# A change to a kernel

A Trainium2 kernel in Tile. Each change is traced through the code before it is run; then its result is given, and at the end why.

## The inputs

From the reference program:

~~~python
D_MODEL = 2048
BATCH = 1
SEQ = 256
DEPTH = 2
N_MIXERS = 2
N_A_LAYERS = (DEPTH + 1) // 2
N_B_LAYERS = DEPTH // 2
EPS = 1e-6
NEG = -1e30
A_HEAD_DIM = 128
A_HEADS_PER_GROUP = 4
A_PATTERNS = ((128, 1), (512, 4), (2048, 16))
A_N_GROUPS = len(A_PATTERNS)
A_HEADS = A_HEADS_PER_GROUP * A_N_GROUPS
A_QKV_W = A_HEADS * A_HEAD_DIM
A_OUT_W = A_HEADS_PER_GROUP * A_HEAD_DIM
QBLK = 128
CHUNK = 128
B_GROUPS = 12
B_GROUP_W = 128
B_W = B_GROUPS * B_GROUP_W
MEM_LEN = 256
MEM_HEADS = 4
MEM_HEAD_DIM = 128
MEM_W = MEM_HEADS * MEM_HEAD_DIM
A_IN = 3 * A_QKV_W + MEM_W
A_OUT_IN = A_OUT_W + MEM_W
B_IN = 2 * B_W + MEM_W
B_OUT_IN = B_W + MEM_W
FF = 5632
CONV_W = 3
kernel_name = "hybrid_dilated_sgu_memory_encoder"
_drawn_inputs = setup_inputs
def setup_inputs(seed: int = 0) -> dict:
    key = jax.random.key(seed)
    ks = jax.random.split(key, 20)
    def nrm(k, shape, scale):
        return jax.random.normal(k, shape, jnp.float32) * scale
    D = D_MODEL
    return {
        "x": nrm(ks[0], (BATCH, SEQ, D), 1.0),
        "mem": nrm(ks[1], (BATCH, MEM_LEN, D), 1.0),
        "mix_norm_g": 1.0 + nrm(ks[2], (DEPTH, D), 0.02),
        "ffn_norm_g": 1.0 + nrm(ks[3], (DEPTH, D), 0.02),
        "mem_norm_g": 1.0 + nrm(ks[4], (DEPTH, D), 0.02),
        "w_mem_kv": nrm(ks[5], (DEPTH, D, 2 * MEM_W), D ** -0.5),
        "a_w_in": nrm(ks[6], (N_A_LAYERS, D, A_IN), D ** -0.5),
        "a_w_out": nrm(ks[7], (N_A_LAYERS, A_OUT_IN, D), A_OUT_IN ** -0.5),
        "b_w_in": nrm(ks[8], (N_B_LAYERS, D, B_IN), D ** -0.5),
        "b_v_norm_g": 1.0 + nrm(ks[9], (N_B_LAYERS, B_W), 0.02),
        "b_w_s": nrm(ks[10], (N_B_LAYERS, B_GROUPS, CHUNK, CHUNK), CHUNK ** -0.5),
        "b_s_bias": 1.0 + nrm(ks[11], (N_B_LAYERS, B_GROUPS, CHUNK), 0.02),
        "b_w_out": nrm(ks[12], (N_B_LAYERS, B_OUT_IN, D), B_OUT_IN ** -0.5),
        "ffn_w_up": nrm(ks[13], (DEPTH, D, 2 * FF), D ** -0.5),
        "ffn_conv_w": nrm(ks[14], (DEPTH, CONV_W, 2 * FF), CONV_W ** -0.5),
        "ffn_conv_b": nrm(ks[15], (DEPTH, 2 * FF), 0.02),
        "ffn_w_down": nrm(ks[16], (DEPTH, FF, D), FF ** -0.5),
        "final_norm_g": 1.0 + nrm(ks[17], (D,), 0.02),
    }
def setup_inputs(seed=0):
    import zlib
    import numpy as np
    out = dict(_drawn_inputs(seed))
    spreads = {}
    factors = {'mix_norm_g': 3.373,
     'mem_norm_g': 8.0,
     'b_v_norm_g': 27.246,
     'b_s_bias': 29.713,
     'final_norm_g': 7.958,
     'ffn_norm_g': 8.0,
     'ffn_conv_b': 8.0}
    for name, (base, spread) in spreads.items():
        noise = np.random.default_rng([zlib.crc32(name.encode()), seed]).standard_normal(out[name].shape)
        drawn = base * np.exp(spread * noise) if base else spread * noise
        out[name] = jnp.asarray(drawn.astype(out[name].dtype))
    for name, factor in factors.items():
        out[name] = (out[name] * factor).astype(out[name].dtype)
    return out
~~~

## The kernel

This version passes the check below. Parts that the changes do not touch are left out, as marked.

~~~python
from contextlib import ExitStack
from functools import partial
import concourse.bass as bass
import concourse.tile as tile
from concourse import mybir
from concourse._compat import with_exitstack
from concourse.masks import make_identity
F16 = mybir.dt.float16
F32 = mybir.dt.float32
I32 = mybir.dt.int32
AF = mybir.ActivationFunctionType
ALU = mybir.AluOpType
AX = mybir.AxisListType
P = 128
T = 256
D = 2048
KD = D // P
# ... lines 18 to 24 stand in the diff
NG = 3
BG = 12
E_SCALE = 128 ** -0.5
SLOPES = [2.0 ** (-8.0 * (i + 1) / 12) for i in range(12)]
DILATION = (1, 4, 16)
SIDE = (64, 64, 64)
SW = 64.0
S_CAT = (1.0, 0.25)
S_ACT = 0.125
# ... lines 34 to 39 stand in the diff
@with_exitstack
def trunk(ctx: ExitStack, tc: tile.TileContext, xT, memT, par, w, wsT, sbias, out):
    nc = tc.nc
# ... lines 43 to 59 stand in the diff
    km = pool.tile([P, NH, 2 * T], F16, name="km")
    vm = pool.tile([P, 2, 2, FG], F16, name="vm")
    qm = pool.tile([P, NH, 2 * T], F16, name="qm")
    pending = []
    fine = [0]
# ... lines 65 to 78 stand in the diff
            f = slice(n * KC * FG // loads, (n + 1) * KC * FG // loads)
            nc.sync.dma_start(out=raw[:, f], in_=src[:, f])
        for n in range(pieces):
# ... lines 82 to 113 stand in the diff
                for k in range(KC):
                    kk = c * KC + k
                    ah = act[:, kk, t * P:(t + 1) * P]
                    al = act[:, kk, T + t * P:T + (t + 1) * P]
                    PE.matmul(ps[t], ah, hi[:, k, :], start=(kk == 0), stop=False)
                    PE.matmul(ps[t], ah, lo[:, k, :], start=False, stop=False)
# ... lines 120 to 139 stand in the diff
        S.activation(s, mean, AF.Sqrt)
        V.reciprocal(dst, s)
        V.tensor_tensor(q, dst, dst, op=ALU.mult)
        V.scalar_tensor_tensor(q, q, -0.5, mean, op0=ALU.mult, op1=ALU.mult)
        V.scalar_tensor_tensor(dst, q, 1.5, dst, op0=ALU.add, op1=ALU.mult)
# ... lines 145 to 165 stand in the diff
                S.activation(self.sum4, src, AF.Square)
                return
            sq = mp.tile([P, KC, T], F32, name="sq4")
            S.activation(sq, src, AF.Square)
            V.tensor_tensor(self.sum4, self.sum4, sq, op=ALU.add)
            if c == KD // KC - 1:
                V.tensor_tensor(self.sum4[:, :2, :], self.sum4[:, :2, :], self.sum4[:, 2:, :], op=ALU.add)
                self.part, self.last = self.sum4[:, 0, :], [self.sum4[:, 1, :]]
        def rstd(self, r_tok, idle=False):
            if idle:
                keep_clock(WARM[1])
            ps = misc.tile([P, FG], F32, name="misc")
            parts = [self.part] + self.last
            for i, sq in enumerate(parts):
                for t in range(2):
                    PE.matmul(ps[:, t:t + 1], sq[:, t * P:(t + 1) * P], ones[:, :1], start=(i == t == 0), stop=(i == len(parts) - 1 and t == 1))
            if idle:
                keep_clock(WARM[2])
            mean = tmp.tile([P, 2], F32, name="mean")
            V.tensor_scalar(mean, ps[:, :2], 1.0 / D, EPS, op0=ALU.mult, op1=ALU.add)
            rsqrt(r_tok, mean, 2)
    def over_partitions(r_tok):
        dg = tmp.tile([P, 2, P], F32, name="dg", bufs=1)
        V.tensor_scalar(dg[:, 0, :], ident, r_tok[:, 0:1], None, op0=ALU.mult)
        S.activation(dg[:, 1, :], ident, AF.Copy, scale=r_tok[:, 1:2])
# ... lines 191 to 197 stand in the diff
        if idle:
            keep_clock(WARM[3])
        for k in range(KD):
            h = tmp.tile([P, T], F32, name="h")
            o, i, s = h, src[:, k, :], r
            if halves:
                o = h.rearrange("p (a t) -> p a t", a=2)
# ... lines 205 to 215 stand in the diff
    def products(out, pairs):
        pairs = [(a[i], b[j]) for a, b in pairs for i, j in ((0, 0), (0, 1), (1, 0))]
        for n, (a, b) in enumerate(pairs):
            PE.matmul(out, a, b, start=(n == 0), stop=(n == len(pairs) - 1))
    def softmax(dst, s, scale, n):
        m = tmp.tile([P, n], F32, name=f"sm_m{n}")
        l = tmp.tile([P, n], F32, name=f"sm_l{n}")
        r = tmp.tile([P, n], F32, name=f"sm_r{n}")
        e = s
        if n > 1:
            e = at[-1].tile([P, FG], F32, name="s").rearrange("p (n f) -> p n f", n=n)
        V.tensor_reduce(m, s, axis=AX.X, op=ALU.max)
# ... lines 228 to 236 left out
        ps = misc.tile([P, FG], F32, name="misc").bitcast(F16).rearrange("p (b t) -> p b t", b=8)
# ... lines 238 to 241 left out
    def mem_attention(cat, k0, scale):
        pf, pT = {}, {}
        def scores(h):
            ps = misc.tile([P, FG], F32, name="misc")
            for t in range(2):
                q = [qm[:, h, i * T + t * P:i * T + (t + 1) * P] for i in range(2)]
                k = [km[:, h, i * T:(i + 1) * T] for i in range(2)]
                products(ps[:, t * T:(t + 1) * T], [(q, k)])
            pf[h] = at[-1].tile([P, 2, 2, T], F16, name="pf")
            softmax(pf[h], ps.rearrange("p (t s) -> p t s", t=2), E_SCALE / (S_QKV * S_QKV), 2)
        def turn(h):
            pT[h] = transposed([pf[h][:, i, t, m * P:(m + 1) * P] for i in range(2) for m in range(2) for t in range(2)])
        def values(h):
            po = misc.tile([P, FG], F32, name="misc")
            products(po[:, :T], [([vm[:, m, i, h * P:(h + 1) * P] for i in range(2)],
                                  [pT[h][:, i * 4 + m * 2:i * 4 + m * 2 + 2, :].rearrange("p a t -> p (a t)")
                                   for i in range(2)]) for m in range(2)])
# ... lines 259 to 306 stand in the diff
            cat = mp.tile([P, 2 * NH, 2 * T], F16, name="cat")
            v = mp.tile([P, 2, 2, NH * NG * P], F16, name="v")
# ... lines 309 to 316 stand in the diff
                V.tensor_scalar(dist, dist, float(-T), None, op0=ALU.add)
                S.activation(dist, dist, AF.Abs)
                V.tensor_scalar(near, dist, float(SIDE[0]), NEG, op0=ALU.is_gt, op1=ALU.mult)
                for g in (1, 2):
                    V.tensor_scalar(dj, di[:, 1, :], DILATION[g] - 1, None, op0=ALU.bitwise_and)
                    V.tensor_scalar(comb[:, g - 1, :], dj, 0.0, NEG, op0=ALU.is_gt, op1=ALU.mult)
            def v_out(g):
                def f(t, ps):
                    c = slice(g * FG, (g + 1) * FG)
                    split_n(v[:, t, 0, c], v[:, t, 1, c], ps, S_QKV / SW)
# ... lines 327 to 347 stand in the diff
                                       (slice(4, 6), slice(1, 3), near[:, 1:3, :], 0)):
                        V.scalar_tensor_tensor(bias[h][:, o, :], dist[:, d, :], -SLOPES[g * NH + h], z,
                                               op0=ALU.mult, op1=ALU.add)
                ps = misc.tile([P, FG], F32, name="misc")
                b = 0
                while b < 4:
                    g, a = cols[t][b]
                    n = 2 if g == 0 else 1
                    q = [qk[h][:, g, i * T + t * P:i * T + (t + 1) * P] for i in range(2)]
                    k = [qk[h][:, NG + g, i * T + a * P:i * T + (a + n) * P] for i in range(2)]
                    products(ps[:, b * P:(b + n) * P], [(q, k)])
                    b += n
                s = mt.tile([P, FG], F32, name="s").unsqueeze(1)
                V.scalar_tensor_tensor(s[:, 0, :], ps, E_SCALE / (S_QKV * S_QKV),
                                       bias[h][:, 2 - 2 * t:6 - 2 * t, :].rearrange("p b t -> p (b t)"),
                                       op0=ALU.mult, op1=ALU.add)
                pf[h, t] = mt.tile([P, 2, 1, FG], F16, name="pf")
                softmax(pf[h, t], s, 1.0, 1)
            def turn(h, t):
                pT[h, t] = transposed([pf[h, t][:, i, 0, b * P:(b + 1) * P] for i in range(2) for b in range(4)])
            def values(h, t):
                if t == 0:
                    po[h] = misc.tile([P, FG], F32, name="misc")
                products(po[h][:, t * P:(t + 1) * P],
                         [([v[:, a, i, (h * NG + g) * P:(h * NG + g + 1) * P] for i in range(2)],
                           [pT[h, t][:, i * 4 + b, :] for i in range(2)]) for b, (g, a) in enumerate(cols[t])])
# ... lines 374 to 397 stand in the diff
            nc.sync.dma_start(out=ws, in_=wsT.rearrange("p g q -> p (g q)"))
            nc.sync.dma_start(out=sb, in_=sbias)
            split_n(wss[:, 0, :], wss[:, 1, :], ws, SW)
            V.tensor_scalar(bv, prm[:, C_BV:C_BV + BG], 1.0 / (SW * S_QKV), None, op0=ALU.mult)
            def v_out(g):
# ... lines 403 to 417 stand in the diff
                rsqrt(rs, ss, 2)
                V.tensor_scalar(rs, rs, S_QKV, None, op0=ALU.mult)
                for c in range(3):
# ... lines 421 to 495 stand in the diff
    norm_split(xs, x, C_FFN + KD, squares, idle=True)
    squares = Squares()
    ffn(1, squares)
    r_tok = tmp.tile([P, 2], F32, name="r_tok")
    squares.rstd(r_tok, True)
    r = over_partitions(r_tok)
    k = 0
    for n in (1, 3, 4, 4, 4):
        V.tensor_tensor(x[:, k:k + n, :], x[:, k:k + n, :], r.unsqueeze(1).to_broadcast([P, n, T]), op=ALU.mult)
        nc.sync.dma_start(out=out[:, k:k + n, :], in_=x[:, k:k + n, :])
        k += n
def kernel(**inputs):
    import numpy as np
    import concourse.bacc as bacc
    from concourse.bass_utils import run_bass_kernel_spmd as run
    a = {k: np.asarray(v) for k, v in inputs.items()}
    def blocks(m, kc=KC):
        k, f = m.shape
        fw = KC * FG // kc
        return np.ascontiguousarray(m.reshape(k // (kc * P), kc, P, f // fw, fw).transpose(3, 0, 2, 1, 4))
    def cols(v):
        return v.reshape(-1, P).T
    def rows_t(m):
# ... lines 519 to 541 stand in the diff
    par += [cols(a["final_norm_g"]), cols(a["b_v_norm_g"][0])]
    par += [cols(a["ffn_conv_w"][i][q]) for i in range(2) for q in range(3)]
    par += [cols(a["ffn_conv_b"][i]) for i in range(2)]
    arrays["par"] = np.ascontiguousarray(np.concatenate(par, axis=1))
    arrays["wsT"] = np.ascontiguousarray(a["b_w_s"][0].transpose(2, 0, 1))
    arrays["sbias"] = np.ascontiguousarray(np.broadcast_to(a["b_s_bias"][0][None], (P, BG, P)))
    nc = bacc.Bacc("TRN2", target_bir_lowering=False, num_devices=1)
    ap = {n: nc.dram_tensor(n, v.shape, mybir.dt.from_np(v.dtype), kind="ExternalInput").ap()
          for n, v in arrays.items()}
    out = nc.dram_tensor("outT", (P, KD, T), F32, kind="ExternalOutput").ap()
# ... lines 552 to 557 left out
~~~

## The check

Each version is built for the chip and then run in the instruction-level simulator with its race detector on. The run must end, and the outputs must be finite and agree with the reference within bounds. A version can fail by a data race, a semaphore race, a deadlock, NaN or inf, wrong values, a read of memory that it has not written, or a refusal by the build. The simulator fills memory that was never written with NaN and refuses most reads of bytes that still belong to an earlier tile. Tile gives a tile its slot at its first write; tiles of one tag take their slots in the order in which the code first writes them, while other ready work may be reordered; a deadlock over slots is found when the kernel is built. The race detector takes semaphore waits and drains, with what follows from them, as order. Queue order serves between TensorE's matmuls and transposes, except in the row-tile case below; on another engine it does not order a compute instruction's write after an earlier compute instruction's read, whatever the distance. It also counts as data races, when nothing orders them, two engines on one PSUM bank and 32-partition quadrant, reads included; two matmuls from different row tiles of one tiling mode into one bank and quadrant; and two Pool instructions in which different Q7 cores both read or both write the same 16 partitions, the cores being counted from each operand's start partition. A wait on an engine's compute instruction covers its earlier compute instructions. Most reads of SBUF or PSUM bytes last written under another tensor's name are refused, padding included.

## Change 1, to the kernel above

~~~diff
--- before.py
+++ after.py
@@ -18,7 +18,9 @@
 FF = 5632
 FT = FF // P
 KC = 4
+KB = 8
 FG = 512
+PW = 2 * P
 EPS = 1e-6
 NEG = -1e30
 NH = 4
@@ -34,6 +36,10 @@
 S_QKV = 16.0
 S_P = 16384.0
 PIECES, FINE = 2, 8
+CX = 4096.0
+UP_FORM = (False, True)
+IN_FORM = (False, True)
+DOWN_K = 32
 WARM = (36, 32, 36, 24)
 C_MEM, C_MIX, C_FFN, C_FIN, C_BV, C_CW, C_CB = 0, 32, 64, 96, 112, 124, 124 + 528
 C_ALL = C_CB + 176
@@ -43,17 +49,19 @@
     V, S, PE = nc.vector, nc.scalar, nc.tensor
     pool = ctx.enter_context(tc.tile_pool(name="pool", bufs=1))
     wraw = ctx.enter_context(tc.tile_pool(name="wraw", bufs=3))
-    wsp = ctx.enter_context(tc.tile_pool(name="wsp", bufs=4))
+    wsp = ctx.enter_context(tc.tile_pool(name="wsp", bufs=3))
+    wsum = ctx.enter_context(tc.tile_pool(name="wsum", bufs=2))
     tmp = ctx.enter_context(tc.tile_pool(name="tmp", bufs=2))
-    acc = ctx.enter_context(tc.tile_pool(name="acc", bufs=5, space=bass.MemoryType.PSUM))
+    acc = ctx.enter_context(tc.tile_pool(name="acc", bufs=3, space=bass.MemoryType.PSUM))
+    accb = ctx.enter_context(tc.tile_pool(name="accb", bufs=2, space=bass.MemoryType.PSUM))
     misc = ctx.enter_context(tc.tile_pool(name="misc", bufs=3, space=bass.MemoryType.PSUM))
     x = pool.tile([P, KD, T], F32, name="x")
     xs = pool.tile([P, KD, 2 * T], F16, name="xs")
+    xu = pool.tile([P, KD, 2 * T], F16, name="xu")
     prm = pool.tile([P, C_ALL], F32, name="prm")
     ident = pool.tile([P, P], F32, name="ident")
     ident16 = pool.tile([P, P], F16, name="ident16")
     ones = pool.tile([P, P], F32, name="ones")
-    busy = pool.tile([P, P], F16, name="busy")
     rm = pool.tile([P, 2], F32, name="rm")
     rmb = pool.tile([P, T], F32, name="rmb")
     ms = pool.tile([P, KD, 2 * T], F16, name="ms")
@@ -65,14 +73,14 @@
     def step():
         if pending:
             pending.pop(0)()
-    def block(name, g, c, kc=KC, loads=1, beside=None):
+    def block_n(name, g, c, loads=1, beside=None):
         step()
         pieces = FINE if fine[0] > 0 else PIECES
         fine[0] -= 1
         raw = wraw.tile([P, KC * FG], F32, name="raw")
-        src = w[name][g, c].rearrange("p k f -> p (k f)")
         hi = wsp.tile([P, KC * FG], F16, name="whi")
         lo = wsp.tile([P, KC * FG], F16, name="wlo")
+        src = w[name][g, c].rearrange("p k f -> p (k f)")
         for n in range(loads):
             if beside is not None:
                 beside(n)
@@ -82,32 +90,109 @@
             f = slice(n * KC * FG // pieces, (n + 1) * KC * FG // pieces)
             S.activation(hi[:, f], raw[:, f], AF.Copy, scale=SW)
             V.scalar_tensor_tensor(lo[:, f], raw[:, f], SW, hi[:, f], op0=ALU.mult, op1=ALU.subtract)
-        return hi.rearrange("p (k f) -> p k f", k=kc), lo.rearrange("p (k f) -> p k f", k=kc)
-    def project_t(name, g, act, nk, evac, kc=KC, before=None, loads=1, beside=None):
-        nj = KC * FG // kc // P
-        ps = [acc.tile([P, 2 * T], F32, name="acc") for _ in range(nj)]
-        for c in range(nk // kc):
+        return hi.rearrange("p (k f) -> p k f", k=KC), lo.rearrange("p (k f) -> p k f", k=KC)
+    def block_t(name, g, k0, kc, form):
+        step()
+        pieces = FINE if fine[0] > 0 else PIECES
+        fine[0] -= 1
+        raw = wraw.tile([P, KC * FG], F32, name="raw")
+        hi = wsp.tile([P, KC * FG], F16, name="whi")
+        lo = wsp.tile([P, KC * FG], F16, name="wlo")
+        n = 2 * kc * P
+        src = w[name][g, k0 * P * PW:(k0 + kc) * P * PW].rearrange("(p x) -> p x", p=P)
+        rows = [z[:, :n].rearrange("p (j f) -> p j f", j=2) for z in (raw, hi, lo)]
+        nc.sync.dma_start(out=raw[:, :n], in_=src)
+        tiles = [z[:, :n].rearrange("p (j k f) -> p j k f", j=2, k=kc) for z in (hi, lo)]
+        if not form:
+            for i in range(pieces):
+                f = slice(i * kc * P // pieces, (i + 1) * kc * P // pieces)
+                r, h, l = (z[:, :, f] for z in rows)
+                S.activation(h, r, AF.Copy, scale=SW)
+                V.scalar_tensor_tensor(l, r, SW, h, op0=ALU.mult, op1=ALU.subtract)
+            return tiles
+        r, h, l = rows
+        s2 = wsum.tile([P, KB * P], F16, name="ws2")
+        s41 = wsum.tile([P, KC * FG], F16, name="ws41")
+        S.activation(hi[:, :n], raw[:, :n], AF.Copy, scale=SW)
+        S.activation(raw[:, :n], raw[:, :n], AF.Copy, scale=SW * CX)
+        V.scalar_tensor_tensor(l[:, 0, :], h[:, 0, :], -CX, r[:, 0, :], op0=ALU.mult, op1=ALU.add)
+        V.scalar_tensor_tensor(l[:, 1, :], h[:, 1, :], -1.0 - CX, r[:, 1, :], op0=ALU.mult, op1=ALU.add)
+        V.tensor_tensor(s2[:, :n // 2], l[:, 1, :], l[:, 0, :], op=ALU.subtract)
+        V.tensor_tensor(s41[:, :n].rearrange("p (j f) -> p j f", j=2), h,
+                        s2[:, :n // 2].unsqueeze(1).to_broadcast([P, 2, n // 2]), op=ALU.add)
+        return tiles + [s2[:, :n // 2].rearrange("p (k f) -> p k f", k=kc),
+                        s41[:, :n].rearrange("p (j k f) -> p j k f", j=2, k=kc)]
+    def project_t(name, g, act, nk, evac, sums=None, form=0, before=None, kb=KB):
+        a = acc.tile([P, FG], F32, name="acc")
+        b = accb.tile([P, FG], F32, name="accb") if form else None
+        done = [0, 0]
+        blocks = [(k0, min(kb, nk - k0)) for k0 in range(0, nk, kb)]
+        last = [blocks[-1][0] + blocks[-1][1], min(form, nk)]
+        def mm(bank, at, n, weights, moving, stop=False):
+            PE.matmul((a, b)[bank][:, at:at + n], weights, moving, start=done[bank] == 0, stop=stop)
+            done[bank] = 1
+        for c, (k0, kc) in enumerate(blocks):
             if before is not None:
                 before(c)
-            hi, lo = block(name, g, c, kc, *((loads, beside) if c == 0 else ()))
-            for j in range(nj):
-                if 2 * j == nj:
+            parts = block_t(name, g, k0, kc, k0 < form)
+            hi, lo = parts[:2]
+            end = k0 + kc == nk
+            if k0 < form:
+                s2, s41 = parts[2:]
+                for k in range(kc):
+                    mm(0, 0, T, hi[:, 0, k, :], act(k0 + k)[:, :T])
+                    mm(0, 0, P, hi[:, 0, k, :], act(k0 + k)[:, T:T + P])
+                step()
+                for k in range(kc):
+                    mm(0, T, T, hi[:, 1, k, :], act(k0 + k)[:, :T])
+                    mm(0, T, P, hi[:, 1, k, :], sums(k0 + k)[:, 3 * P:])
+                stop = k0 + kc == last[1]
+                for k in range(kc):
+                    mm(1, 0, P, lo[:, 0, k, :], act(k0 + k)[:, :P])
+                for k in range(kc):
+                    mm(1, P, P, lo[:, 1, k, :], sums(k0 + k)[:, 2 * P:3 * P])
+                for k in range(kc):
+                    mm(1, 3 * P, P, s2[:, k, :], sums(k0 + k)[:, P:2 * P])
+                for k in range(kc):
+                    mm(1, 2 * P, P, s41[:, 1, k, :], sums(k0 + k)[:, :P], stop=stop and k == kc - 1)
+                for k in range(kc):
+                    mm(0, P, P, s41[:, 0, k, :], act(k0 + k)[:, T + P:], stop=end and k == kc - 1)
+                continue
+            for j in range(2):
+                if j == 1:
                     step()
-                f = slice(j * P, (j + 1) * P)
-                for k in range(kc):
-                    kk = c * kc + k
-                    PE.matmul(ps[j], hi[:, k, f], act[:, kk, :], start=(kk == 0), stop=False)
-                for k in range(kc):
-                    kk = c * kc + k
-                    PE.matmul(ps[j][:, T:], lo[:, k, f], act[:, kk, :T], start=False, stop=(kk == nk - 1))
-        for j in range(nj):
-            evac(j, ps[j])
-    def project_n(name, g, act, nk, evac, before=None):
+                for k in range(kc):
+                    mm(0, j * T, T, hi[:, j, k, :], act(k0 + k)[:, :T])
+                    mm(0, j * T, T, hi[:, j, k, :], act(k0 + k)[:, T:])
+                for k in range(kc):
+                    mm(0, j * T, T, lo[:, j, k, :], act(k0 + k)[:, :T], stop=end and j == 1 and k == kc - 1)
+        if not form:
+            evac(g, a.rearrange("p (j t) -> p j t", j=2))
+            return
+        r = tmp.tile([P, FG], F32, name="wr", bufs=1)
+        q = tmp.tile([P, 3 * P], F32, name="wq", bufs=1)
+        S.activation(r[:, :P], b[:, :P], AF.Copy, scale=1.0 / CX)
+        S.activation(q, b[:, P:], AF.Copy, scale=1.0 / CX)
+        v = q[:, 2 * P:]
+        V.tensor_tensor(v, v, r[:, :P], op=ALU.add)
+        V.tensor_tensor(r[:, P:3 * P].rearrange("p (a t) -> p a t", a=2), q[:, :2 * P].rearrange("p (a t) -> p a t", a=2),
+                        v.unsqueeze(1).to_broadcast([P, 2, P]), op=ALU.add)
+        V.tensor_tensor(r[:, 3 * P:], r[:, P:2 * P], q[:, P:2 * P], op=ALU.add)
+        V.tensor_tensor(r, a, r, op=ALU.add)
+        evac(g, r.rearrange("p (j t) -> p j t", j=2))
+    def form_sums(d, a):
+        a1, a2, l1, l2 = (a[:, :, i * P:(i + 1) * P] for i in range(4))
+        s1, s2, s3, s4 = (d[:, :, i * P:(i + 1) * P] for i in range(4))
+        V.scalar_tensor_tensor(s1, l2, CX, a2, op0=ALU.mult, op1=ALU.add)
+        V.tensor_tensor(s2, a1, s1, op=ALU.subtract)
+        V.tensor_tensor(s3, a2, a1, op=ALU.subtract)
+        V.scalar_tensor_tensor(s4, s2, 1.0 / CX, l1, op0=ALU.mult, op1=ALU.add)
+    def project_n(name, g, act, nk, evac, before=None, loads=1, beside=None):
         ps = [acc.tile([P, FG], F32, name="acc") for _ in range(2)]
         for c in range(nk // KC):
             if before is not None:
                 before(c)
-            hi, lo = block(name, g, c)
+            hi, lo = block_n(name, g, c, *((loads, beside) if c == 0 else ()))
             for t in range(2):
                 if t == 1:
                     step()
@@ -120,20 +205,14 @@
                     PE.matmul(ps[t], al, hi[:, k, :], start=False, stop=(kk == nk - 1))
         for t in range(2):
             evac(t, ps[t])
-    def join(dst, ps):
-        b = tmp.tile([P, T], F32, name="jb")
-        S.activation(b, ps[:, T:], AF.Copy)
-        V.tensor_tensor(dst, ps[:, :T], b, op=ALU.add)
     def split(dst, src, scale):
         S.activation(dst[:, :, :T], src, AF.Copy, scale=scale)
-        V.scalar_tensor_tensor(dst[:, :, T:], src, scale, dst[:, :, :T], op0=ALU.mult, op1=ALU.subtract)
+        V.scalar_tensor_tensor(dst[:, :, T:2 * T], src, scale, dst[:, :, :T], op0=ALU.mult, op1=ALU.subtract)
     def split_n(hi, lo, src, scale):
         S.activation(hi, src, AF.Copy, scale=scale)
         V.scalar_tensor_tensor(lo, src, scale, hi, op0=ALU.mult, op1=ALU.subtract)
-    def join_split(dst, ps):
-        a = tmp.tile([P, T], F32, name="ja")
-        join(a, ps)
-        split_n(dst[:, :T], dst[:, T:], a, S_QKV / SW)
+    def split_pair(dst, src):
+        split_n(dst[:, :, :T], dst[:, :, T:], src, S_QKV / SW)
     def rsqrt(dst, mean, n):
         s = tmp.tile([P, n], F32, name=f"rq_s{n}", bufs=1)
         q = tmp.tile([P, n], F32, name=f"rq_q{n}", bufs=1)
@@ -145,21 +224,21 @@
     def keep_clock(n):
         ps = misc.tile([P, FG], F32, name="misc")
         for _ in range(n):
-            PE.matmul(ps[:, :P], busy, busy, start=True, stop=True)
+            PE.matmul(ps[:, :P], ident16, ident16, start=True, stop=True)
     class Squares:
-        def add(self, k, src):
-            if k == 0:
-                self.part = tmp.tile([P, T], F32, name="part", bufs=1)
-                self.last = [tmp.tile([P, T], F32, name="sqlast") for _ in range(2)]
-                S.activation(self.part, src, AF.Square)
-            elif k >= KD - 2:
-                S.activation(self.last[k - KD + 2], src, AF.Square)
+        def add(self, g, src):
+            if g == 0:
+                self.sum2 = tmp.tile([P, 2, T], F32, name="part", bufs=1)
+                S.activation(self.sum2, src, AF.Square)
             else:
-                sq = tmp.tile([P, T], F32, name="sq")
+                sq = tmp.tile([P, 2, T], F32, name="sq", bufs=1)
                 S.activation(sq, src, AF.Square)
-                V.tensor_tensor(self.part, self.part, sq, op=ALU.add)
-            if k == 4:
-                S.activation(tmp.tile([P, 1], F32, name="warm"), self.part[:, :1], AF.Sqrt)
+                if g == KD // 2 - 1:
+                    self.part, self.last = self.sum2[:, 0, :], [self.sum2[:, 1, :], sq[:, 0, :], sq[:, 1, :]]
+                else:
+                    V.tensor_tensor(self.sum2, self.sum2, sq, op=ALU.add)
+            if g == 2:
+                S.activation(tmp.tile([P, 1], F32, name="warm"), self.sum2[:, 0, :1], AF.Sqrt)
         def add_chunk(self, c, src, mp):
             if c == 0:
                 self.sum4 = mp.tile([P, KC, T], F32, name="sum4", bufs=2)
@@ -191,7 +270,7 @@
         ps = misc.tile([P, FG], F32, name="misc")
         PE.matmul(ps[:, :T], ones, dg.rearrange("p a t -> p (a t)"), start=True, stop=True)
         return ps[:, :T]
-    def norm_split(dst, src, col, squares, halves=False, idle=False):
+    def norm_split(dst, src, col, squares, halves=False, idle=False, sums=True):
         r_tok = tmp.tile([P, 2], F32, name="r_tok")
         squares.rstd(r_tok, idle)
         r = over_partitions(r_tok)
@@ -205,11 +284,12 @@
                 i, s = (z.rearrange("p (t a) -> p a t", a=2) for z in (i, s))
             V.scalar_tensor_tensor(o, i, prm[:, col + k:col + k + 1], s, op0=ALU.mult, op1=ALU.mult)
             split(dst[:, k:k + 1, :], h.unsqueeze(1), 1.0)
-    def k_out(j, ps):
-        a = tmp.tile([P, T], F32, name="ja")
-        join(a, ps)
-        V.tensor_tensor(a, a, rmb, op=ALU.mult)
-        split_n(km[:, j, :T], km[:, j, T:], a, 1.0)
+            if sums and k % 4 == 3:
+                form_sums(xu[:, k - 3:k + 1, :], dst[:, k - 3:k + 1, :])
+    def k_out(g, src):
+        a = tmp.tile([P, 2, T], F32, name="ja", bufs=1)
+        V.tensor_tensor(a, src, rmb.unsqueeze(1).to_broadcast([P, 2, T]), op=ALU.mult)
+        split_n(km[:, 2 * g:2 * g + 2, :T], km[:, 2 * g:2 * g + 2, T:], a, 1.0)
     def v_out(t, ps):
         split_n(vm[:, t, 0, :], vm[:, t, 1, :], ps, rm[:, t:t + 1])
     at = []
@@ -259,48 +339,53 @@
             split(cat[:, k0 + h:k0 + h + 1, :], po[:, :T].unsqueeze(1), scale / (S_QKV * S_P))
         s, t, v = ([partial(f, h) for h in range(NH)] for f in (scores, turn, values))
         return [s[0], s[1], t[0], s[2], v[0], t[1], s[3], v[1], t[2], v[2], t[3], v[3]]
-    def residual(name, act, nk, scale, squares, halves=False, last=False):
-        def add_out(g):
-            def f(j, ps):
-                xx = x[:, g * 4 + j, :]
-                o, a, b = xx, ps[:, :T], ps[:, T:]
-                if halves:
-                    o = xx.rearrange("p (t a) -> p a t", a=2)
-                    a, b = (z.rearrange("p (a t) -> p a t", a=2) for z in (a, b))
-                V.scalar_tensor_tensor(o, a, scale, o, op0=ALU.mult, op1=ALU.add)
-                V.scalar_tensor_tensor(o, b, scale, o, op0=ALU.mult, op1=ALU.add)
-                squares.add(g * 4 + j, xx)
-                if last:
-                    S.activation(xx, xx, AF.Copy, scale=prm[:, C_FIN + g * 4 + j:C_FIN + g * 4 + j + 1])
-            return f
-        for g in range(4):
-            project_t(name, g, act, nk, add_out(g))
+    def residual(name, act, nk, scale, squares, halves=False, last=False, sums=None, form=0):
+        def add_out(g, src):
+            xx = x[:, 2 * g:2 * g + 2, :]
+            if halves:
+                for j in range(2):
+                    o = xx[:, j, :].rearrange("p (t a) -> p a t", a=2)
+                    V.scalar_tensor_tensor(o, src[:, j, :].rearrange("p (a t) -> p a t", a=2), scale, o, op0=ALU.mult, op1=ALU.add)
+            else:
+                V.scalar_tensor_tensor(xx, src, scale, xx, op0=ALU.mult, op1=ALU.add)
+            squares.add(g, xx)
+            if last:
+                for j in range(2):
+                    k = 2 * g + j
+                    S.activation(x[:, k, :], x[:, k, :], AF.Copy, scale=prm[:, C_FIN + k:C_FIN + k + 1])
+        for g in range(KD // 2):
+            project_t(name, g, act, nk, add_out, sums, form if g > 0 else 0)
+    xact, xsum = lambda k: xs[:, k, :], lambda k: xu[:, k, :]
     def ffn(i, squares):
         with tc.tile_pool(name=f"ffn{i}", bufs=1) as fp, tc.tile_pool(name=f"fft{i}", bufs=2) as ft:
             act = fp.tile([P, FT, 2 * T], F16, name="act")
-            for g in range(FF // FG):
+            for g in range(FT // 2):
                 gate = {}
                 for half in range(2):
-                    o = ft.tile([P, 4, T], F32, name=f"conv{half}")
+                    o = ft.tile([P, 2, T], F32, name=f"conv{half}", bufs=2 - half)
+                    o0 = ft.tile([P, 2, T], F32, name="conv0t", bufs=1)
                     gate[half] = o
-                    def conv(j, ps, half=half, o=o, g=g):
-                        a = ft.tile([P, T], F32, name="a")
-                        join(a, ps)
-                        f = half * FT + g * 4 + j
-                        cw = C_CW + i * 264 + f
-                        tap = [prm[:, cw + q * 88:cw + q * 88 + 1] for q in range(3)]
-                        cb = prm[:, C_CB + i * 88 + f:C_CB + i * 88 + f + 1]
-                        S.activation(o[:, j, :], a, AF.Identity, bias=cb, scale=tap[1])
-                        V.scalar_tensor_tensor(o[:, j, 1:], a[:, :T - 1], tap[0], o[:, j, 1:],
-                                               op0=ALU.mult, op1=ALU.add)
-                        V.scalar_tensor_tensor(o[:, j, :T - 1], a[:, 1:], tap[2], o[:, j, :T - 1],
-                                               op0=ALU.mult, op1=ALU.add)
-                    project_t(f"up{i}", 2 * g + half, xs, KD, conv)
+                    def conv(q, src, half=half, o=o, o0=o0, g=g):
+                        for j in range(2):
+                            f = half * FT + g * 2 + j
+                            cw = C_CW + i * 264 + f
+                            tap = [prm[:, cw + z * 88:cw + z * 88 + 1] for z in range(3)]
+                            cb = prm[:, C_CB + i * 88 + f:C_CB + i * 88 + f + 1]
+                            S.activation(o[:, j, :], src[:, j, :], AF.Identity, bias=cb, scale=tap[1])
+                            S.activation(o0[:, j, :], src[:, j, :], AF.Copy, scale=tap[0])
+                            V.scalar_tensor_tensor(o[:, j, :T - 1], src[:, j, 1:], tap[2], o[:, j, :T - 1],
+                                                   op0=ALU.mult, op1=ALU.add)
+                    project_t(f"up{i}", 2 * g + half, xact, KD, conv, xsum, KD if UP_FORM[half] else 0)
+                    V.tensor_tensor(o[:, :, 1:], o[:, :, 1:], o0[:, :, :T - 1], op=ALU.add)
                     if half == 0:
                         S.activation(o, o, AF.Gelu)
                 V.tensor_tensor(gate[0], gate[0], gate[1], op=ALU.mult)
-                split(act[:, g * 4:(g + 1) * 4, :], gate[0], S_ACT)
-            residual(f"down{i}", act, FT, 1.0 / (SW * S_ACT), squares, last=i == 1)
+                split(act[:, g * 2:(g + 1) * 2, :], gate[0], S_ACT)
+            room = lambda k, n=KB: (xs, xu)[k // KD][:, k % KD:k % KD + n, :]
+            for k in range(0, DOWN_K, KB):
+                form_sums(room(k), act[:, k:k + KB, :])
+            residual(f"down{i}", lambda k: act[:, k, :], FT, 1.0 / (SW * S_ACT), squares, last=i == 1,
+                     sums=lambda k: room(k, 1)[:, 0, :], form=DOWN_K)
     def mixer_a(later):
         with tc.tile_pool(name="ma", bufs=1) as mp, tc.tile_pool(name="mat", bufs=2) as mt:
             at.append(mt)
@@ -309,8 +394,8 @@
             dist = mp.tile([P, 3, P], F32, name="dist")
             near = mp.tile([P, 3, P], F32, name="near")
             comb = mp.tile([P, 2, P], F32, name="comb")
-            di = mp.tile([P, 3, P], I32, name="di")
             def masks():
+                di = mt.tile([P, FG], F32, name="s").bitcast(I32)[:, :3 * P].rearrange("p (a t) -> p a t", a=3)
                 dj = mt.tile([P, FG], F32, name="s").bitcast(I32)[:, :P]
                 nc.gpsimd.iota(di, pattern=[[-1, 3], [-2, P]], base=T + 1, channel_multiplier=2)
                 V.tensor_copy(dist, di)
@@ -327,21 +412,18 @@
                 return f
             pending.extend(mem_attention(cat, 0, S_CAT[0]) + [masks] + later)
             for g in range(3):
-                project_n("ain", 1 + g, xs, KD, v_out(g))
+                project_n("ainv", g, xs, KD, v_out(g))
             qk, bias = {}, {}
-            def qk_out(g):
-                def f(j, ps):
-                    n = g * 4 + j
-                    h, r = divmod(n, 2 * NG)
-                    if r == 0:
-                        qk[h] = mt.tile([P, 2 * NG, 2 * T], F16, name="qk")
-                    join_split(qk[h][:, r, :], ps)
-                return f
+            def qk_out(g, src):
+                h, r = divmod(2 * (g - 2), 2 * NG)
+                if r == 0:
+                    qk[h] = mt.tile([P, 2 * NG, 2 * T], F16, name="qk")
+                split_pair(qk[h][:, r:r + 2, :], src)
             cols = (((1, 0), (2, 0), (0, 0), (0, 1)), ((0, 0), (0, 1), (1, 1), (2, 1)))
             pf, pT, po = {}, {}, {}
             def scores(h, t):
                 if t == 0:
-                    bias[h] = mt.tile([P, 6, P], F32, name="bias")
+                    bias[h] = mt.tile([P, 6, P], F32, name="bias", bufs=1)
                     for o, d, z, g in ((slice(0, 2), slice(0, 2), near[:, 0:2, :], 0),
                                        (slice(2, 3), slice(1, 2), comb[:, 0:1, :], 1),
                                        (slice(3, 4), slice(1, 2), comb[:, 1:2, :], 2),
@@ -374,24 +456,24 @@
                 if t == 1:
                     split(cat[:, NH + h:NH + h + 1, :], po[h][:, :T].unsqueeze(1), S_CAT[0] / (S_QKV * S_P))
             done = 0
-            for g in range(6):
-                project_t("ain", 4 + g, xs, KD, qk_out(g))
-                while done < NH and (done + 1) * 2 * NG <= (g + 1) * 4:
+            for g in range(2 * NH * NG // 2):
+                project_t("ain", 2 + g, xact, KD, qk_out, xsum, KD if IN_FORM[g % 2] else 0)
+                while done < NH and (done + 1) * 2 * NG <= (g + 1) * 2:
                     first, mid, end = ([partial(f, done, t) for t in range(2)] for f in (scores, turn, values))
                     wait = [] if done == NH - 1 else [lambda: None]
                     pending.extend(first[:1] + wait + first[1:] + wait + mid[:1] + wait + mid[1:] + end)
                     done += 1
             fine[0] = 8
-            project_t("kvk", 0, ms, KD, k_out, kc=8)
+            project_t("kvk", 0, mact, KD, k_out, kb=KC)
             squares = Squares()
-            residual("aout", cat, 2 * NH, 1.0 / (SW * S_CAT[0]), squares, halves=True)
+            residual("aout", lambda k: cat[:, k, :], 2 * NH, 1.0 / (SW * S_CAT[0]), squares, halves=True)
             return squares
     def mixer_b():
         with tc.tile_pool(name="mb", bufs=1) as mp:
             cat = mp.tile([P, BG + NH, 2 * T], F16, name="cat")
             v = mp.tile([P, 2, BG * P], F32, name="v")
-            vs = mp.tile([P, 2, 2, BG * P], F16, name="vs")
-            ws = mp.tile([P, BG * P], F32, name="ws")
+            vs = xu.rearrange("p k c -> p (k c)")[:, :4 * BG * P].rearrange("p (t i c) -> p t i c", t=2, i=2)
+            ws = wraw.tile([P, KC * FG], F32, name="raw")[:, :BG * P]
             wss = mp.tile([P, 2, BG * P], F16, name="wss")
             sb = mp.tile([P, BG, P], F32, name="sb")
             bv = mp.tile([P, BG], F32, name="bv")
@@ -403,15 +485,17 @@
                 def f(t, ps):
                     S.activation(v[:, t, g * FG:(g + 1) * FG], ps, AF.Gelu, scale=1.0 / SW)
                 return f
-            project_t("bin", 0, xs, KD, qm_out)
+            for g in range(2):
+                project_t("bin", g, xact, KD, qm_out)
             with tc.tile_pool(name="mbm", bufs=2) as mm:
                 at.append(mm)
                 pending.extend(mem_attention(cat, BG, S_CAT[1]))
                 for g in range(3):
-                    project_n("bin", 1 + g, xs, KD, v_out(g))
+                    project_n("binv", g, xs, KD, v_out(g))
             with tc.tile_pool(name="mbt", bufs=2) as mt:
                 ss = mt.tile([P, 2], F32, name="ss")
                 rs = mt.tile([P, 2], F32, name="rs")
+                ws = wraw.tile([P, KC * FG], F32, name="raw")[:, :BG * P]
                 for t in range(2):
                     S.activation(ws, v[:, t, :], AF.Square, accum_out=ss[:, t:t + 1])
                 V.tensor_scalar(ss, ss, 1.0 / (BG * P), EPS, op0=ALU.mult, op1=ALU.add)
@@ -421,75 +505,79 @@
                     for t in range(2):
                         f = slice(c * FG, (c + 1) * FG)
                         split_n(vs[:, t, 0, f], vs[:, t, 1, f], v[:, t, f], rs[:, t:t + 1])
-                for g in range(3):
-                    o = mt.tile([P, 4, T], F32, name="u")
-                    def u_out(j, ps, o=o, g=g):
-                        f = g * 4 + j
-                        a = mt.tile([P, T], F32, name="ua")
-                        join(a, ps)
-                        S.activation(o[:, j, :], a, AF.Gelu, scale=1.0 / SW)
+                for g in range(BG // 2):
+                    o = mt.tile([P, 2, T], F32, name="u")
+                    def u_out(z, src, o=o, g=g):
+                        S.activation(o, src, AF.Gelu, scale=1.0 / SW)
                         pm = misc.tile([P, FG], F32, name="misc")
-                        ff = slice(f * P, (f + 1) * P)
-                        for c in range(2):
-                            products(pm[:, c * P:(c + 1) * P], [([vs[:, c, i, ff] for i in range(2)], [wss[:, i, ff] for i in range(2)])])
-                        mx = mt.tile([P, 2, P], F32, name="mx")
-                        V.scalar_tensor_tensor(mx, pm[:, :T].rearrange("p (c t) -> p c t", c=2),
-                                               bv[:, f:f + 1],
-                                               sb[:, f:f + 1, :].to_broadcast([P, 2, P]), op0=ALU.mult, op1=ALU.add)
-                        V.tensor_tensor(o[:, j, :], o[:, j, :], mx.rearrange("p c t -> p (c t)"), op=ALU.mult)
-                    project_t("bin", 4 + g, xs, KD, u_out)
-                    split(cat[:, g * 4:(g + 1) * 4, :], o, S_CAT[1])
+                        for j in range(2):
+                            ff = slice((2 * g + j) * P, (2 * g + j + 1) * P)
+                            for c in range(2):
+                                products(pm[:, j * T + c * P:j * T + (c + 1) * P], [([vs[:, c, i, ff] for i in range(2)], [wss[:, i, ff] for i in range(2)])])
+                        mx = mt.tile([P, 2, T], F32, name="mx")
+                        for j in range(2):
+                            f = 2 * g + j
+                            V.scalar_tensor_tensor(mx[:, j, :].rearrange("p (c t) -> p c t", c=2), pm[:, j * T:(j + 1) * T].rearrange("p (c t) -> p c t", c=2),
+                                                   bv[:, f:f + 1],
+                                                   sb[:, f:f + 1, :].to_broadcast([P, 2, P]), op0=ALU.mult, op1=ALU.add)
+                        V.tensor_tensor(o, o, mx, op=ALU.mult)
+                    project_t("bin", 2 + g, xact, KD, u_out)
+                    split(cat[:, g * 2:(g + 1) * 2, :], o, S_CAT[1])
                 squares = Squares()
-                residual("bout", cat, BG + NH, 1.0 / (SW * S_CAT[1]), squares)
+                residual("bout", lambda k: cat[:, k, :], BG + NH, 1.0 / (SW * S_CAT[1]), squares)
                 return squares
     make_identity(nc, ident)
     V.tensor_copy(ident16, ident)
     V.memset(ones, 1.0)
     S.activation(tmp.tile([P, 1], F32, name="warm"), ones[:, :1], AF.Sqrt)
-    V.memset(busy, 1.0)
     keep_clock(WARM[0])
-    def qm_out(j, ps):
-        join_split(qm[:, j, :], ps)
-    with tc.tile_pool(name="mem", bufs=1) as mpool:
-        mraw = mpool.tile([P, KD, T], F32, name="mraw")
-        with tc.tile_pool(name="sums", bufs=1) as sums:
-            nc.sync.dma_start(out=prm[:, :C_CW], in_=par[:, :C_CW])
-            msq, xsq = Squares(), Squares()
-            fine[0] = 12
-            def mem_in(c, a, b):
-                nc.sync.dma_start(out=mraw[:, a:b, :], in_=memT[:, a:b, :])
-                for k in range(a, b):
-                    split_n(ms[:, k, :T], ms[:, k, T:], mraw[:, k, :], prm[:, C_MEM + k:C_MEM + k + 1])
-                if b % KC == 0:
-                    msq.add_chunk(c, mraw[:, c * KC:b, :], sums)
-            def x_in(c):
-                nc.sync.dma_start(out=x[:, c * 4:(c + 1) * 4, :], in_=xT[:, c * 4:(c + 1) * 4, :])
-                xsq.add_chunk(c, x[:, c * 4:(c + 1) * 4, :], sums)
-                if c == 3:
-                    norm_split(xs, x, C_MIX, xsq, halves=True)
-            def mem_ahead(c):
-                if c > 0:
-                    mem_in(c, c * KC, (c + 1) * KC)
-                if c == 3:
-                    msq.rstd(rm)
-                    V.tensor_scalar(rm, rm, S_QKV / SW, None, op0=ALU.mult)
-                    S.activation(rmb, over_partitions(rm), AF.Copy)
-            project_t("kv0", 0, ms, KD, k_out, before=mem_ahead, loads=4, beside=lambda n: mem_in(0, n, n + 1))
-            project_n("kv0", 1, ms, KD, v_out, before=x_in)
-            nc.sync.dma_start(out=prm[:, C_CW:], in_=par[:, C_CW:])
-            project_t("ain", 0, xs, KD, qm_out)
-            V.tensor_scalar(prm[:, C_CW:C_CB], prm[:, C_CW:C_CB], 1.0 / SW, None, op0=ALU.mult)
-        def mem_again(c):
-            for k in range(c * KC, (c + 1) * KC):
-                split_n(ms[:, k, :T], ms[:, k, T:], mraw[:, k, :], prm[:, C_MEM + KD + k:C_MEM + KD + k + 1])
-        squares = mixer_a([partial(mem_again, c) for c in range(4)])
+    mact = lambda k: ms[:, k, :]
+    def qm_out(g, src):
+        split_pair(qm[:, 2 * g:2 * g + 2, :], src)
+    with tc.tile_pool(name="sums", bufs=1) as sums:
+        mraw = sums.tile([P, KD, T], F32, name="mraw")
+        nc.sync.dma_start(out=prm[:, :C_CW], in_=par[:, :C_CW])
+        msq, xsq = Squares(), Squares()
+        fine[0] = 12
+        def mem_in(c, a, b):
+            nc.sync.dma_start(out=mraw[:, a:b, :], in_=memT[:, a:b, :])
+            for k in range(a, b):
+                split_n(ms[:, k, :T], ms[:, k, T:], mraw[:, k, :], prm[:, C_MEM + k:C_MEM + k + 1])
+            if b % KC == 0:
+                msq.add_chunk(c, mraw[:, c * KC:b, :], sums)
+        def x_in(c):
+            nc.sync.dma_start(out=x[:, c * 4:(c + 1) * 4, :], in_=xT[:, c * 4:(c + 1) * 4, :])
+            xsq.add_chunk(c, x[:, c * 4:(c + 1) * 4, :], sums)
+            if c == 3:
+                norm_split(xs, x, C_MIX, xsq, halves=True)
+        def mem_ahead(c):
+            if c > 0:
+                mem_in(c, c * KC, (c + 1) * KC)
+            if c == 3:
+                msq.rstd(rm)
+                V.tensor_scalar(rm, rm, S_QKV / SW, None, op0=ALU.mult)
+                S.activation(rmb, over_partitions(rm), AF.Copy)
+        project_n("kv0v", 0, ms, KD, v_out, before=mem_ahead, loads=4, beside=lambda n: mem_in(0, n, n + 1))
+        for g in range(2):
+            project_t("kv0k", g, mact, KD, k_out, before=lambda c, g=g: x_in(2 * g + c))
+        nc.sync.dma_start(out=prm[:, C_CW:], in_=par[:, C_CW:])
+        for g in range(2):
+            project_t("ain", g, xact, KD, qm_out, xsum, KD if IN_FORM[g % 2] else 0)
+        V.tensor_scalar(prm[:, C_CW:C_CB], prm[:, C_CW:C_CB], 1.0 / SW, None, op0=ALU.mult)
+    def mem_again(c):
+        again = wraw.tile([P, KC * FG], F32, name="raw").rearrange("p (k t) -> p k t", k=KB)
+        nc.sync.dma_start(out=again, in_=memT[:, c * KB:(c + 1) * KB, :])
+        for n in range(KB):
+            k = c * KB + n
+            split_n(ms[:, k, :T], ms[:, k, T:], again[:, n, :], prm[:, C_MEM + KD + k:C_MEM + KD + k + 1])
+    squares = mixer_a([partial(mem_again, c) for c in range(2)])
     fine[0] = 8
     norm_split(xs, x, C_FFN, squares)
-    project_t("kvk", 1, ms, KD, lambda j, ps: k_out(2 + j, ps), kc=8)
+    project_t("kvk", 1, mact, KD, k_out, kb=KC)
     squares = Squares()
     ffn(0, squares)
     fine[0] = 8
-    norm_split(xs, x, C_MIX + KD, squares)
+    norm_split(xs, x, C_MIX + KD, squares, sums=False)
     project_n("kvv", 0, ms, KD, v_out)
     squares = mixer_b()
     fine[0] = 8
@@ -519,23 +607,32 @@
         return np.ascontiguousarray(m.T.reshape(KD, P, T).transpose(1, 0, 2))
     def take(m, parts):
         return np.concatenate([m[:, s:e] for s, e in parts], axis=1)
-    win = a["a_w_in"][0]
+    def pairs(m, kb=KB):
+        k, f = m.shape
+        parts = []
+        for k0 in range(0, k, kb * P):
+            b = m[k0:k0 + kb * P].reshape(-1, P, f // PW, 2, P).transpose(2, 1, 3, 0, 4)
+            parts.append(b.reshape(f // PW, -1))
+        return np.ascontiguousarray(np.concatenate(parts, axis=1))
+    win, bin_, kv = a["a_w_in"][0], a["b_w_in"][0], a["w_mem_kv"]
     hd = lambda which, g, h: (which * 1536 + (g * NH + h) * P, which * 1536 + (g * NH + h + 1) * P)
     order = [(4608, 5120)]
-    order += [hd(2, g, h) for h in range(NH) for g in range(NG)]
     for h in range(NH):
         order += [hd(0, g, h) for g in range(NG)] + [hd(1, g, h) for g in range(NG)]
-    arrays = {"w_ain": blocks(take(win, order))}
-    arrays["w_bin"] = blocks(take(a["b_w_in"][0], [(3072, 3584), (1536, 3072), (0, 1536)]))
-    arrays["w_aout"] = blocks(np.concatenate([a["a_w_out"][0][512:], a["a_w_out"][0][:512]]))
-    arrays["w_bout"] = blocks(a["b_w_out"][0])
-    up = [s for g in range(FF // FG) for s in ((g * FG, (g + 1) * FG), (FF + g * FG, FF + (g + 1) * FG))]
-    arrays["w_kv0"] = blocks(a["w_mem_kv"][0])
-    arrays["w_kvk"] = blocks(a["w_mem_kv"][1][:, :FG], kc=8)
-    arrays["w_kvv"] = blocks(a["w_mem_kv"][1][:, FG:])
+    arrays = {"w_ain": pairs(take(win, order))}
+    arrays["w_ainv"] = blocks(take(win, [hd(2, g, h) for h in range(NH) for g in range(NG)]))
+    arrays["w_bin"] = pairs(take(bin_, [(3072, 3584), (0, 1536)]))
+    arrays["w_binv"] = blocks(take(bin_, [(1536, 3072)]))
+    arrays["w_aout"] = pairs(np.concatenate([a["a_w_out"][0][512:], a["a_w_out"][0][:512]]))
+    arrays["w_bout"] = pairs(a["b_w_out"][0])
+    arrays["w_kv0k"] = pairs(kv[0][:, :FG])
+    arrays["w_kv0v"] = blocks(kv[0][:, FG:])
+    arrays["w_kvk"] = pairs(kv[1][:, :FG], KC)
+    arrays["w_kvv"] = blocks(kv[1][:, FG:])
+    up = [s for g in range(FF // PW) for s in ((g * PW, (g + 1) * PW), (FF + g * PW, FF + (g + 1) * PW))]
     for i in range(2):
-        arrays[f"w_up{i}"] = blocks(take(a["ffn_w_up"][i], up))
-        arrays[f"w_down{i}"] = blocks(a["ffn_w_down"][i])
+        arrays[f"w_up{i}"] = pairs(take(a["ffn_w_up"][i], up))
+        arrays[f"w_down{i}"] = pairs(a["ffn_w_down"][i])
     arrays["xT"] = rows_t(a["x"][0])
     arrays["memT"] = rows_t(a["mem"][0])
     par = [cols(a[n][i]) for n in ("mem_norm_g", "mix_norm_g", "ffn_norm_g") for i in range(2)]
~~~

### Trace

1. The diff, in order.
 - Constants `KB=8`, `PW=256`, `CX`, `UP_FORM`, `IN_FORM`, `DOWN_K=32`.
 - Pools: `wsp` 4 to 3, new `wsum`, `acc` 5 to 3, new `accb` 2; `xu` added, `busy` dropped.
 - `block` becomes `block_n` and `block_t`; `project_t` handles two column tiles in one bank, optionally a seven-product form; `form_sums` is new.
 - `join` and `join_split` go; `Squares.add` takes pairs; `keep_clock` uses `ident16`.
 - `residual`, `ffn`, `mixer_a` (`di` in tag "s", `bias` bufs=1), `mixer_b` (`vs` in `xu`, `ws` in tag "raw") are rewritten.
 - Setup: `mraw` lives in `sums`, and `mem_again` reloads from DRAM.
 - Host: `pairs` packs weights.

2. PSUM: `acc` 3 + `accb` 2 + `misc` 3 = 8 banks of 2 KiB. All tiles are [P,512] F32. It fits exactly.

3. SBUF in bytes. `pool`: x, xs, xu, ms 4×16384 = 65536; prm 3328; ident, ident16, ones 1280; rm 32; rmb 1024; km, vm, qm 12288: 83488. `wraw` 24576, `wsp` 24576, `wsum` 2×(2048+4096) = 12288: 144928. `tmp`: wr 2048, wq 1536, part 2048, sq 2048, ja 2048, h 2048, dg 1024, small ones about 640: about 158370. In `ffn`, act 45056 and conv0 4096, conv1 2048, conv0t 2048 give about 211620 against about 208 KiB. In `mixer_b` with `mbm`: 41024 + s, pf and a turned tile at two slots, 12288: about 211680. Mixer A: 24576 + about 27650, so about 210600. All fit on the printed lines; the hidden `transposed` and softmax lines may hold tiles that cannot be counted exactly.

4. Does `pairs` match `block_t`? The transpose gives (g, p, j, k, f) per `kb` block, concatenated. `k0 * P * PW` is the length of the preceding blocks; `"(p x) -> p x"` gives x = 2·kc·128 = (j k f). Down: 44 = 5×8+4, last k0=40, kc=4, n=1024, within `raw`. `kvk` is packed with KC and read with `kb=KC`. Column order: `ain` pairs 0 and 1 are qm; pair 2+g gives divmod(2g, 6), r = 0, 2, 4. `bin` has qm at 0 and 1, u from 2. `up` alternates gate and value 256 wide, index 2g+half. The layouts agree.

5. Does the seven-product form compute the same? Let L0 = CX·lo0, L1 = CX·lo1 − h1, s2w = L1−L0, s41_j = h_j+s2w; s1 = a2+CX·l2, s2 = a1−s1, s3 = a2−a1, s4 = s2/CX+l1.
 - (0, first half): h0a1 + h0l1 + L0a1/CX. Right.
 - (0, second): h0a2 + h0l2 + s2w·l2, plus (L1s3+s2w·s2+L0a1)/CX = lo0a2 − s2w·l2. Right.
 - (1, first): h1a1 + h1s4 + (s41_1·s1+s2w·s2+L0a1)/CX = h1a1+h1l1+lo1a1. The h1(a1−a2)/CX terms cancel.
 - (1, second): h1a2 + h1l2 + lo1a2. Right.
 Bank b holds L0a1, L1s3, s41_1·s1, s2w·s2 at 0, P, 2P, 3P; `q` is b[P:], `v` is its third part plus r[:P]. The indices agree. Rounding lands in terms divided by 4096, so fp16 operands suffice, and magnitudes stay near 4 times the activation, far under the fp16 limit.

6. Accumulation bits. `start=done[bank] == 0` only on a bank's first matmul; later columns first arrive with start False. By the Trainium skill's PSUM page, `first_mm` clears the whole bank's bits and a later matmul overwrites where the bit is clear. So [T:2T] and b's later quarters are overwritten, then accumulated. All outputs span 128 partitions. Stops: form=KD ends on `s41[:, 0, k, :]`; down ends in the plain branch at k0=40, with bank b stopped at k0=24 by `last[1]`=32. `done` is fresh per call.

7. In-place `raw`. S reads raw into hi, then S rewrites raw elementwise, then V reads h and r. Tile orders these accesses, S to V included. `r, h, l` cover only :n, so padding is not read.

8. Who writes xu before its reads? `norm_split` writes four k at a time for mixer A, FFN 0 and FFN 1. `sums=False` precedes mixer B, whose `bin` and `bout` use form 0, so `xsum` is never read there; `vs` takes 6144 of 8192 elements, all written by the c, t loops. In `ffn`, `room` overwrites xs (k 0..15) and xu (16..31) after all `up` matmuls were traced; the tile dependencies hold these writes back. `residual` reads k up to 31 for g>0.

9. Pending steps. Mixer A queues 12 + masks + 2 = 15, against 3×4×2 = 24 steps. Each head queues 9 against 3 projections×4 = 12 steps; the last queues 6 against `kvk`'s 8 before `aout`. Mixer B: 12 against 24 before `mbm` closes. None outlives its pool.

10. Slot cycles. `masks` holds di and dj in the two "s" slots with no other "s" between. `again` takes a raw slot inside `step()` and frees after eight splits. `ws` in raw frees after `split_n`; the second is write-only scratch for `accum_out`. `wr`, `wq` with bufs=1: evacuation readers are emitted before the next projection. `bias` bufs=1: scores(h,1) precedes scores(h+1,0). conv1 likewise is consumed before the next g, and conv0t before the next half. No cycle appears.

11. `Squares`: at g==7 `sq` (bufs=1) stays until `rstd`, with no later sq before it; part plus three gives 16 tiles of squares. `x_in(2*g+c)` runs 0..3, and rm, rmb are ready from `mem_ahead(3)` before k_out.

12. Operand legality: no instruction takes two PSUM inputs on V (`V.tensor_tensor(r, a, r)` has one); Pool's `iota` writes SBUF `di`. S and V reads of one bank, as in `split_pair(…, src)`, are separated by Tile's bank tracking. `ident16` is written before `keep_clock`. Conv: `o[:, :, 1:] += o0[:, :, :T-1]` is tap 0, as before.

13. Forecast: no fault was found. The riskiest new access is the start-once accumulation into quarters of `b` and `a`, closed by `start=done[bank] == 0`. The tightest remaining point is SBUF, about 1.3 KiB spare with a few lines unseen.

Verdict before the run: it passes the check (chance of passing: 83 in 100).

### Result

The version passed the check. It also gave the right result on a Trainium2 chip.

## Why change 1 passed

A near version read memory that it had not written, or went out of bounds:

~~~text
RuntimeError: Attempt to read data for sbuf tensor cat_1125 (id: 98) accessed memory that's potentially conflicting with
  - mraw_140 (line 538, id: 20)
~~~

From that version to this one:

~~~diff
--- before.py
+++ after.py
@@ -123,9 +123,9 @@
         return tiles + [s2[:, :n // 2].rearrange("p (k f) -> p k f", k=kc),
                         s41[:, :n].rearrange("p (j k f) -> p j k f", j=2, k=kc)]
-    def project_t(name, g, act, nk, evac, sums=None, form=0, before=None):
+    def project_t(name, g, act, nk, evac, sums=None, form=0, before=None, kb=KB):
         a = acc.tile([P, FG], F32, name="acc")
         b = accb.tile([P, FG], F32, name="accb") if form else None
         done = [0, 0]
-        blocks = [(k0, min(KB, nk - k0)) for k0 in range(0, nk, KB)]
+        blocks = [(k0, min(kb, nk - k0)) for k0 in range(0, nk, kb)]
         last = [blocks[-1][0] + blocks[-1][1], min(form, nk)]
         def mm(bank, at, n, weights, moving, stop=False):
@@ -465,5 +465,5 @@
                     done += 1
             fine[0] = 8
-            project_t("kvk", 0, mact, KD, k_out)
+            project_t("kvk", 0, mact, KD, k_out, kb=KC)
             squares = Squares()
             residual("aout", lambda k: cat[:, k, :], 2 * NH, 1.0 / (SW * S_CAT[0]), squares, halves=True)
@@ -574,5 +574,5 @@
     fine[0] = 8
     norm_split(xs, x, C_FFN, squares)
-    project_t("kvk", 1, mact, KD, k_out)
+    project_t("kvk", 1, mact, KD, k_out, kb=KC)
     squares = Squares()
     ffn(0, squares)
@@ -608,9 +608,9 @@
     def take(m, parts):
         return np.concatenate([m[:, s:e] for s, e in parts], axis=1)
-    def pairs(m):
+    def pairs(m, kb=KB):
         k, f = m.shape
         parts = []
-        for k0 in range(0, k, KB * P):
-            b = m[k0:k0 + KB * P].reshape(-1, P, f // PW, 2, P).transpose(2, 1, 3, 0, 4)
+        for k0 in range(0, k, kb * P):
+            b = m[k0:k0 + kb * P].reshape(-1, P, f // PW, 2, P).transpose(2, 1, 3, 0, 4)
             parts.append(b.reshape(f // PW, -1))
         return np.ascontiguousarray(np.concatenate(parts, axis=1))
@@ -628,5 +628,5 @@
     arrays["w_kv0k"] = pairs(kv[0][:, :FG])
     arrays["w_kv0v"] = blocks(kv[0][:, FG:])
-    arrays["w_kvk"] = pairs(kv[1][:, :FG])
+    arrays["w_kvk"] = pairs(kv[1][:, :FG], KC)
     arrays["w_kvv"] = blocks(kv[1][:, FG:])
     up = [s for g in range(FF // PW) for s in ((g * PW, (g + 1) * PW), (FF + g * PW, FF + (g + 1) * PW))]
~~~

Steps queued in `pending` run only at `step()` calls. In mixer A the last head queues 6 (`wait` is empty for it), and the last, `values(3, 1)`, writes `cat[:, 7:8, :]` through `split`. All 6 must run before `aout` reads that slice.

`project_t` calls `step()` once in `block_t` and once at `if j == 1`, so twice a block. With `kb=KC`, `kvk` has 16/4 = 4 blocks, hence 8 calls, and 6 are enough to drain. With the near version's KB it had 2 blocks and 4 calls, leaving `values(3, 0)` and `values(3, 1)`. In `aout`'s first projection, `block_t` pops the former; the j = 0 matmuls then read `act` for k = 0 to 7; only afterwards does the j = 1 step issue the write of slice 7. Tile orders accesses as traced, so it cannot put a later write before an earlier read.

The message fits: a read of `cat` met bytes of `mraw`, from the closed `sums` pool. It names no slice; slice 7 follows from the count. The deciding rule, that most reads of bytes last written under another name are refused, comes from the check and the message; the step counts come from the code. `pairs(..., KC)` packs the weights to match.

The trace in hindsight. The forecast was right. Step 9 decided it: "the last queues 6 against `kvk`'s 8 before `aout`". Recounted, that is 4 blocks of 2 calls against 2 + 2 + 2 entries, and it is exactly the margin the near version lacked. Step 13 ranked start-once accumulation as riskiest, although step 9's margin of two calls is where the near version broke. Step 5's "Rounding lands in terms divided by 4096" is too broad: the products with `s4` and with `s41[:, 0, k, :]` go into bank `a`, which is not scaled by `1.0 / CX`; there one factor is itself a small remainder. The space totals of step 3 rested on left-out lines of `softmax` and `transposed`; the pass shows that the tiles fit. It also settles step 10's slot cycles, since the build went through, and the chip run gave the right result with step 6's accumulation.

To carry over. When a change alters how many blocks a projection has, recount the `step()` calls it gives to the queued work, and check that the queue drains before the first read of what the last queued entry writes.
